# A change to a kernel

A Trainium2 kernel in Tile. Each change is traced through the code before it is run; then its result is given, and at the end why.

## The inputs

From the reference program:

~~~python
D_MODEL = 1024
BATCH = 1
SEQ = 128
DEPTH = 1
DEC_BATCH = 1
DEC_SEQ = 1024
PAST_LEN = 128
GRID_W = 64
MIX_WIDTH = D_MODEL
LRU_WIDTH = MIX_WIDTH // 2
LRU_BLOCKS = 8
LRU_BLOCK_W = LRU_WIDTH // LRU_BLOCKS
LRU_CONV_WIDTH = 4
LRU_CONV_PAD_LEFT = 2
LRU_C = 8.0
RET_WIDTH = MIX_WIDTH - LRU_WIDTH
RET_HEADS = 4
RET_HEAD_DIM = RET_WIDTH // RET_HEADS
RET_CHUNK = 128
IN_WIDTH = 2 * LRU_WIDTH + 4 * RET_WIDTH
FFN_HIDDEN = ((8 * D_MODEL // 3 + 127) // 128) * 128
FFN_CONV_WIDTH = 3
N_MOD = 6
EPS = 1e-6
kernel_name = 'hymba_rglru_retention_convffn_dit_step'
~~~

The reference program's inputs, by name, type and shape:

~~~text
x_prompt: float32 [1, 128, 1024]
x_sample: float32 [1, 1024, 1024]
state_lru_fw: float32 [1, 1, 512]
state_lru_bw: float32 [1, 1, 512]
state_ret_fw: float32 [1, 1, 4, 128, 128]
state_ret_bw: float32 [1, 1, 4, 128, 128]
c: float32 [1, 1024]
c_ctx: float32 [1024]
norm1_w: float32 [1, 1024]
w_mod: float32 [1, 1024, 6144]
b_mod: float32 [1, 6144]
w_in: float32 [1, 1024, 3072]
lru_conv_w: float32 [1, 4, 512]
lru_conv_b: float32 [1, 512]
lru_wa_fw: float32 [1, 8, 64, 64]
lru_ba_fw: float32 [1, 512]
lru_wx_fw: float32 [1, 8, 64, 64]
lru_bx_fw: float32 [1, 512]
lru_lambda_fw: float32 [1, 512]
lru_wa_bw: float32 [1, 8, 64, 64]
lru_ba_bw: float32 [1, 512]
lru_wx_bw: float32 [1, 8, 64, 64]
lru_bx_bw: float32 [1, 512]
lru_lambda_bw: float32 [1, 512]
ret_decay_fw: float32 [1, 4]
ret_decay_bw: float32 [1, 4]
ret_gn_w: float32 [1, 512]
w_out: float32 [1, 1024, 1024]
norm2_w: float32 [1, 1024]
ffn_w_gate: float32 [1, 1024, 2816]
ffn_w_up: float32 [1, 1024, 2816]
ffn_conv_w: float32 [1, 3, 3, 2816]
ffn_conv_b: float32 [1, 2816]
ffn_w_down: float32 [1, 2816, 1024]
final_norm_w: float32 [1024]
~~~

## The kernel

This version passes the check below. Parts that the changes do not touch are left out, as marked.

~~~python
import numpy as np
import concourse.bass as bass
import concourse.tile as tile
from concourse import mybir
F32 = mybir.dt.float32
F32R = mybir.dt.float32r
BF16 = mybir.dt.bfloat16
AF = mybir.ActivationFunctionType
ALU = mybir.AluOpType
MUL, ADD, SUB = ALU.mult, ALU.add, ALU.subtract
D = 1024
T = 1152
NB = 3
BW = 384
NT = 9
KD = 8
LW = 512
FH = 2816
NF = 22
EPS = 1e-6
U = T
# ... lines 22 to 33 stand in the diff
        self.v, self.i = views, -1
    def __call__(self):
        self.i += 1
        return self.v[self.i % len(self.v)]
def body(tc, I, O):
    nc = tc.nc
    V, S, G, PE, Q = nc.vector, nc.scalar, nc.gpsimd, nc.tensor, nc.sync
    from contextlib import ExitStack
    ctx = ExitStack()
    with ctx:
# ... lines 44 to 47 left out
        dp = ctx.enter_context(tc.tile_pool(name="dp", bufs=1, space=bass.MemoryType.DRAM))
        ps = pp.tile([128, 8, 512], F32, name="ps")
        ysc = dp.tile([NT, KD, 128, 128], F32, name="ysc")
        x2sc = dp.tile([NT, 128, D], F32, name="x2sc")
        rvec = dp.tile([2, 4, 128], F32, name="rvec")
        tvec = dp.tile([4, 256], F32, name="tvec")
        mrow = dp.tile([2, 2, D], F32, name="mrow")
        def new(n):
            uid[0] += 1
            return cp_.tile([128, n], F32, name="c%d" % uid[0])
        uid = [0]
        ident, par = new(128), new(NP)
        silu_c, Ac1, Bc1, Ac2, Bc2 = (new(16) for _ in range(5))
# ... lines 61 to 67 stand in the diff
            return wp.tile([128, 1024], F32R, name="wh", tag="wh", bufs=3)
        def wl():
            return wp.tile([128, 1024], F32R, name="wl", tag="wl", bufs=3)
        def wg():
            return wp.tile([128, 1024], F32, name="wg", tag="g", bufs=2)
        def wt():
            return wp.tile([128, 1024], F32, name="wt", tag="wt", bufs=2)
        def ht_(n=U, dt=F32R, name="h"):
            return hp.tile([128, n], dt, name=name, tag="h")
        pj = tc.tile_pool(name="pj", bufs=1)
        pq = pj.__enter__()
        def u_(name, n=U, dt=F32):
            return pq.tile([128, n], dt, name=name, tag="u", bufs=NU)
        def t_(name, n, bufs):
# ... lines 82 to 89 stand in the diff
            return ps[:, b0:b0 + NB, 0:BW]
        gb = Rot([0, 3])
        sbk = Rot([6, 7])
        def mm(out, l, r, start, stop):
            PE.matmul(out, l, r, start=start, stop=stop, skip_group_check=True)
        after = None
        def prep(src, n=1024, new=None):
            with tc.high_priority(offset=PREP):
                raw, h, l = (a()[:, :n] for a in new or (wr, wh, wl))
                with tc.issue_after(after) if after else ExitStack():
                    Q.dma_start(raw, src)
# ... lines 101 to 113 stand in the diff
            S.dma_start(row, I["crow"][:, c * D:(c + 1) * D])
            S.activation(row, row, AF.Silu)
            G.partition_broadcast(dst, row)
# ... lines 117 to 141 stand in the diff
        def x_norm(t):
            ss, rs = stat[:, t:t + 1], stat[:, 16 + t:17 + t]
            if t < DSQ:
                S.activation(mj(), xt[t], AF.Square, accum_out=ss)
            else:
                V.scalar_tensor_tensor(mj(), xt[t], 1.0, xt[t], MUL, MUL, accum_out=ss)
            V.tensor_scalar(ss, ss, 1.0 / D, EPS, MUL, ADD)
            G.tensor_tensor(rs, ss, mh[:, 0:1], ALU.pow)
            if t < XS:
                V.tensor_scalar(xt[t], xt[t], rs, None, MUL)
            else:
# ... lines 153 to 161 stand in the diff
            na, y, s, s2, p = (sm[:, 16 * i:16 * i + 16] for i in range(1, 6))
            V.tensor_scalar(na, lamdec, -1.0, None, MUL)
            V.tensor_tensor(na, na, lamdec, ALU.min)
            G.tensor_tensor(y, ecol[:, 0:16], na, ALU.pow)
            V.tensor_scalar(s, y, 2.0, None, ADD)
# ... lines 167 to 170 left out
            for n in (13, 11, 9, 7, 5, 3):
                V.scalar_tensor_tensor(p, p, 1.0 / n, s2, ADD, MUL)
            V.scalar_tensor_tensor(p, p, 1.0, s, ADD, MUL)
            V.tensor_scalar(na, lamdec, -1.0, 0.0, MUL, ALU.max)
            V.scalar_tensor_tensor(p, p, 2.0, na, MUL, ADD)
            V.tensor_scalar(negsp, p[:, 0:8], -8.0, None, MUL)
            V.tensor_scalar(halfsp, p[:, 0:8], 4.0, None, MUL)
            return p
# ... lines 179 to 277 stand in the diff
        V.tensor_copy(vec[:, 8:12], rcol[:, 0:4])
        V.tensor_copy(vec[:, 12:16], rcol[:, 16:20])
        b = sbk()
        PE.transpose(ps[0:16, b, 0:128], vec, ident)
        vrow = t_("so", 128, 1)
        V.tensor_copy(vrow[0:16, :], ps[0:16, b, 0:128])
        for i in range(2):
            Q.dma_start(tvec[:, i * 128:(i + 1) * 128], vrow[4 * i:4 * i + 4, :])
            Q.dma_start(rvec[i], vrow[8 + 4 * i:12 + 4 * i, :])
        def mtile(i, kind, c):
            if i in early:
                return early[i]
# ... lines 290 to 300 stand in the diff
                v = gcol[:, 8 * c:8 * c + 8]
                V.tensor_tensor(v, v, pc(P_BG + 8 * g, 8), ADD)
            b = sbk()
            PE.transpose(ps[0:16, b, 0:128], gcol, ident)
            S.activation(grow[0:16, 0:128], ps[0:16, b, 0:128], AF.Copy)
            Q.dma_start(mrow[g].rearrange("c (k n) -> (c k) n", n=128), grow[0:16, 0:128])
        todo = [(m, k) for m in (1, 2, 3) for k in range(KD)]
        def mod_step():
            if not todo:
                return
            m, k = todo.pop(0)
            with tc.high_priority(offset=PREP):
                mod_bg(m, k, (Bc2, Ac2, gcol)[m - 1], crow, mj(), wg(), True)
            if m == 1:
# ... lines 315 to 322 stand in the diff
            cw = [pc(P_CW + 4 * j + c) for j in range(4)]
            for j in (0, 1, 3):
                for lo, hi in ((0, 128), (128, T)):
                    s, e = (lo + 2 - j, hi) if j < 2 else (lo, hi - 1)
                    V.scalar_tensor_tensor(xc[:, s:e], lx[:, s + j - 2:e + j - 2], cw[j], xc[:, s:e], MUL, ADD)
            xh, xl = u_("xh", dt=F32R), u_("xl", dt=F32R)
            S.activation(xh, xc, AF.Copy)
            V.tensor_tensor(xl, xc, xh.bitcast(F32), SUB)
            yield
            gw = [a.rearrange("p (g m) -> p g m", m=128) for a in wgt]
            def gate(i, dst):
                g = gb()
                gemm_T(g, (gw[0][:, i, :], gw[1][:, i, :]), [xh], [xl])
                S.activation(b3(dst), psg(g), AF.Sigmoid, bias=pc(P_GB + 4 * i + c))
            bufs = []
            for d in range(2):
                bufs.append((u_("P"), u_("Q")))
# ... lines 340 to 342 left out
            for d in range(2):
                P, Qq = bufs[d]
                Tt = u_("T")
                ns, hs = negsp[:, 4 * d + c:4 * d + c + 1], halfsp[:, 4 * d + c:4 * d + c + 1]
                h0 = pc(P_H0 + 4 * d + c)
                S.activation(Tt, P, AF.Tanh, scale=hs)
                S.activation(P, P, AF.Exp, scale=ns)
                V.tensor_tensor(Qq, Qq, xc, MUL)
                V.scalar_tensor_tensor(Tt, P, 1.0, Tt, ADD, MUL)
                V.scalar_tensor_tensor(P, Tt, 2.0, Tt, SUB, MUL)
                S.activation(P, P, AF.Sqrt, scale=-1.0)
                V.tensor_scalar(Tt, Tt, -1.0, 1.0, MUL, ADD)
                V.tensor_tensor(Qq, Qq, P, MUL)
                if d == 0:
                    V.tensor_tensor_scan(P[:, 0:128], Tt[:, 0:128], Qq[:, 0:128], 0.0, MUL, ADD)
                    V.tensor_tensor_scan(P[:, 128:], Tt[:, 128:], Qq[:, 128:], h0, MUL, ADD)
                    V.tensor_copy(nlru[:, c:c + 1], P[:, 0:1])
                else:
                    V.tensor_tensor_scan(P[:, 0:128][:, ::-1], Tt[:, 0:128][:, ::-1], Qq[:, 0:128][:, ::-1],
                                         0.0, MUL, ADD)
                    V.tensor_tensor_scan(P[:, 128:][:, ::-1], Tt[:, 128:][:, ::-1], Qq[:, 128:][:, ::-1],
                                         h0, MUL, ADD)
                    V.tensor_copy(nlru[:, 4 + c:5 + c], P[:, 127:128])
            Pf, Pb = bufs[0][0], bufs[1][0]
            V.tensor_tensor(Pf, Pf, Pb, ADD)
            yield
            gl, = mtile(4 + c, "l", c)
            V.tensor_tensor(Pf, Pf, gl, MUL)
            Q.dma_start(ysc[:, 2 * c].rearrange("t p i -> p t i"), Pf.rearrange("p (t i) -> p t i", i=128))
            yield
        def ret(h):
            RK, = mtile(12 + h, "k", h)
# ... lines 375 to 381 stand in the diff
            for i in range(2):
                Q.dma_start(msk[:, 128 * (i + 1):128 * (i + 2)], rvec[i, h:h + 1].to_broadcast([128, 128]))
            mT, hf, hb = (msk[:, i * 128:(i + 1) * 128] for i in range(3))
# ... lines 385 to 418 stand in the diff
            RG, = mtile(20 + h, "g", h)
            yield
            for blk in range(3):
                b = sbk()
                for i in range(3):
                    t = 3 * blk + i
                    mm(ps[:, b, i * 128:(i + 1) * 128], tl(RK, t), tl(RQ, t), True, True)
                am, qf, qb = t_("am", BW, 1), t_("qf", BW, 1), t_("qb", BW, 1)
                r3 = lambda v: v.rearrange("p (c n) -> p c n", n=128)
                V.tensor_tensor(r3(am), r3(ps[:, b, 0:BW]), bc(mT[:, ::-1]), MUL)
                qs = RQ[:, blk * BW:(blk + 1) * BW]
# ... lines 430 to 436 stand in the diff
                    o = ps[:, bo, i * 128:(i + 1) * 128]
# ... lines 438 to 458 stand in the diff
                for i in range(3):
                    st = bnst[:, 6 * i:6 * i + 6]
                    V.bn_stats(st, ps[:, bo, i * 128:(i + 1) * 128])
                    V.bn_aggr(bnag[:, 2 * i:2 * i + 2], st)
                var, rstd = gsc[:, 0:3], gsc[:, 3:6]
                V.tensor_scalar(var, ag[:, :, 1], EPS, None, ADD)
                G.tensor_tensor(rstd, var, mh[:, 0:3], ALU.pow)
                for i in range(3):
                    V.tensor_scalar(tl(on, i), ps[:, bo, i * 128:(i + 1) * 128], bnag[:, 2 * i:2 * i + 1],
                                    rstd[:, i:i + 1], SUB, MUL)
                b = sbk()
                for i in range(3):
                    PE.transpose(ps[:, b, i * 128:(i + 1) * 128], tl(on, i), ident)
                sl = slice(blk * BW, (blk + 1) * BW)
                V.scalar_tensor_tensor(RG[:, sl], ps[:, b, 0:BW], pc(P_GN + h), RG[:, sl], MUL, MUL)
# ... lines 474 to 490 stand in the diff
        h2 = [fp.tile([128, KD, U], F32R, name="h2%d" % i) for i in range(2)]
        h2h, h2l = ([v[:, k, :] for k in range(KD)] for v in h2)
        woh = [ht_(D, name="woh") for _ in range(KD)]
        wol = [ht_(D, name="wol") for _ in range(KD)]
        Y = {}
        def y_load(t, part):
            if part == 0:
                Y[t] = (wh(), wl())
            y, (h, l) = wr(), Y[t]
            sl = slice(0, 768) if part == 0 else slice(768, 1024)
            ks = slice(0, 6) if part == 0 else slice(6, 8)
            Q.dma_start(y[:, sl].rearrange("p (k i) -> p k i", i=128), ysc[t, ks].rearrange("k p i -> p k i"))
            S.activation(h[:, sl], y[:, sl], AF.Copy)
            V.tensor_tensor(l[:, sl], y[:, sl], h[:, sl].bitcast(F32), SUB)
        def wo_prep(k):
            raw = wr()
            Q.dma_start(raw, I["wout"][k])
            S.activation(woh[k], raw, AF.Copy)
            G.tensor_tensor(wol[k], raw, woh[k].bitcast(F32), SUB)
        def nat(pair, xh, xl, w_h, w_l, first, last, hs=(0, 1)):
            for h in hs:
                for i, (a, w) in enumerate(((xh, w_h), (xh, w_l), (xl, w_h))):
                    mm(ps[:, pair + h, :], a, w[:, h * 512:(h + 1) * 512], first and i == 0, last and i == 2)
        def y_mm(t, k, pair):
            h, l = Y[t]
            sl = slice(k * 128, (k + 1) * 128)
            nat(pair, h[:, sl], l[:, sl], woh[k], wol[k], k == 0, k == KD - 1)
        def post(t, pair):
            xv = wr()
            Q.dma_start(xv, I["x"][t * 128:(t + 1) * 128])
            tm = wt()
            c = 0 if t == 0 else 1
            V.tensor_tensor(tm.rearrange("p (h n) -> p h n", h=2), ps[:, pair:pair + 2, :],
                            g1[c].rearrange("p (h n) -> p h n", h=2), MUL)
            V.tensor_tensor(xv, xv, tm, ADD)
            Q.dma_start(x2sc[t], xv)
            ss, rs = stat[:, t:t + 1], stat[:, 16 + t:17 + t]
            S.activation(tm, xv, AF.Square, accum_out=ss)
# ... lines 529 to 531 left out
            ht = fp.tile([128, KD, 128], F32, name="ht", tag="ht")
            for q in range(2):
# ... lines 534 to 537 left out
                for i in range(4):
                    k = 4 * q + i
                    S.activation(ht[:, k], ps[:, b, i * 128:(i + 1) * 128], AF.Identity,
                                 bias=Bc2[:, 8 * c + k:8 * c + k + 1], scale=Ac2[:, 8 * c + k:8 * c + k + 1])
# ... lines 542 to 571 left out
        acc = [ht_(D, F32, "acc") for t in range(NT)]
        A = [(ht_(name="ah"), ht_(name="al")) for _ in range(2)]
        gr, cvs = ht_(dt=F32, name="gr"), [ht_(dt=F32, name="cva") for _ in range(2)]
        rs3 = lambda v: v[:, 128:].rearrange("p (r c) -> p r c", c=64)
        def ffn_gate(n):
            cva = cvs[n % 2]
            w = prep(I["wffn"][n, 0])
            g = 0
            gemm_T(g, w, h2h, h2l)
            S.activation(b3(cva), psg(g), AF.Identity, bias=pc(P_FB + n), scale=pc(P_FW + 9 * n + 4))
            S.activation(b3(gr), psg(g), AF.Copy)
            gs, cs = rs3(gr), rs3(cva)
            for j in range(9):
                dr, dc = j // 3 - 1, j % 3 - 1
                if dr == 0 and dc == 0:
                    continue
                wt = pc(P_FW + 9 * n + j)
                rl, rh, cl, ch = max(0, -dr), 16 - max(0, dr), max(0, -dc), 64 - max(0, dc)
                o = cs[:, rl:rh, cl:ch]
                V.scalar_tensor_tensor(o, gs[:, rl + dr:rh + dr, cl + dc:ch + dc], wt, o, MUL, ADD)
                if dr == 0:
                    o = cva[:, max(0, -dc):128 - max(0, dc)]
                    V.scalar_tensor_tensor(o, gr[:, max(0, dc):128 - max(0, -dc)], wt, o, MUL, ADD)
            S.activation(cva, cva, AF.Gelu_apprx_tanh)
        def ffn_up(n):
            cva = cvs[n % 2]
            w = prep(I["wffn"][n, 1])
            g = 3
            gemm_T(g, w, h2h, h2l)
            with tc.high_priority(offset=150):
                V.tensor_tensor(b3(cva), b3(cva), psg(g), MUL)
            ah, al = A[n % 2] if n < NF - 1 else (h2h[0], h2l[0])
            S.activation(ah, cva, AF.Copy)
            V.tensor_tensor(al, cva, ah.bitcast(F32), SUB)
            return ah, al
        pf = Rot([6, 3, 0, 6, 3, 6, 0, 6, 0])
        AA = {}
        def down_mm(t, pair, n, w, first, last, hs=(0, 1)):
            ah, al = AA[n]
            sl = slice(t * 128, (t + 1) * 128)
            nat(pair, ah[:, sl], al[:, sl], w[0], w[1], first, last, hs)
        def hv(v):
            return v.rearrange("p (h n) -> p h n", h=2)
        def ffn_down(n):
            w = prep(I["wdown"][n])
            for t in range(NT):
                pair = pf()
                down_mm(t, pair, n, w, True, True)
                if n == 0:
                    V.tensor_copy(hv(acc[t]), ps[:, pair:pair + 2, :])
                else:
# ... lines 623 to 679 stand in the diff
    col = lambda a, n: np.asarray(a).reshape(n, 128).T
    d = {}
    d["x"] = np.concatenate([f["x_prompt"][0], f["x_sample"][0]], 0)
    par = np.zeros((128, NP), np.float32)
    def put(o, a):
        par[:, o:o + a.shape[1]] = a
    put(P_N1, col(f["norm1_w"][0], 8))
    put(P_N2, col(f["norm2_w"][0], 8))
    put(P_CW, col(f["lru_conv_w"][0], 16))
    put(P_CB, col(f["lru_conv_b"][0], 4))
    for i, n in enumerate(("lru_ba_fw", "lru_bx_fw", "lru_ba_bw", "lru_bx_bw")):
        put(P_GB + 4 * i, col(f[n][0], 4))
    for i, s in enumerate(("fw", "bw")):
# ... lines 693 to 696 left out
    bm = f["b_mod"][0].reshape(6, D)
    for i, m in enumerate((1, 0, 3, 4)):
        put(P_BM + 8 * i, col(bm[m], 8))
    put(P_FW, f["ffn_conv_w"][0].reshape(9, NF, 128).transpose(2, 1, 0).reshape(128, 9 * NF))
    put(P_FB, col(f["ffn_conv_b"][0], NF))
# ... lines 702 to 705 left out
    for i, m in enumerate((2, 5)):
        put(P_BG + 8 * i, col(bm[m], 8))
    put(P_C, np.stack([col(f["c_ctx"], 8), col(f["c"][0], 8)], 2).reshape(128, 16))
    d["par"] = par
    d["ident"] = np.eye(128, dtype=np.float32)
    wm = f["w_mod"][0].reshape(D, 6, 8, 128).transpose(1, 2, 3, 0)
    d["wm"] = wm[[1, 3, 4, 2, 5]]
    d["wms"] = f["w_mod"][0].reshape(8, 128, 6, 8, 128)[:, :, 0].transpose(2, 1, 0, 3).reshape(8, 128, 1024)
    d["wms"] = np.stack([wm[0][k] if k in DVE_SHIFT else d["wms"][k] for k in range(8)])
    d["crow"] = np.concatenate([f["c_ctx"], f["c"][0]]).reshape(1, 2 * D)
    d["win"] = f["w_in"][0].reshape(8, 128, 24, 128).transpose(2, 1, 0, 3).reshape(24, 128, 1024)
    d["wfirst"] = d["win"][list(FIRST)].reshape(4, 128, 4, 2, 128).transpose(2, 1, 3, 0, 4).reshape(4, 128, 1024)
    wg = np.zeros((4, 128, 4, 128), np.float32)
# ... lines 719 to 731 left out
def kernel(**inputs):
# ... lines 733 to 736 left out
    I = {n: nc.dram_tensor("in_" + n, a.shape, mybir.dt.from_np(a.dtype), kind="ExternalInput").ap()
         for n, a in arrays.items()}
    O = {n: nc.dram_tensor("out_" + n, s, F32, kind="ExternalOutput").ap() for n, s in _OUTS.items()}
# ... lines 740 to 746 left out
~~~

## The check

Each version is built for the chip and then run in the instruction-level simulator with its race detector on. The run must end, and the outputs must be finite and agree with the reference within bounds. A version can fail by a data race, a semaphore race, a deadlock, NaN or inf, wrong values, a read of memory that it has not written, or a refusal by the build. The simulator fills memory that was never written with NaN and refuses most reads of bytes that still belong to an earlier tile. Tile gives a tile its slot at its first write; tiles of one tag take their slots in the order in which the code first writes them, while other ready work may be reordered; a deadlock over slots is found when the kernel is built. The race detector takes semaphore waits and drains, with what follows from them, as order. Queue order serves between TensorE's matmuls and transposes, except in the row-tile case below; on another engine it does not order a compute instruction's write after an earlier compute instruction's read, whatever the distance. It also counts as data races, when nothing orders them, two engines on one PSUM bank and 32-partition quadrant, reads included; two matmuls from different row tiles of one tiling mode into one bank and quadrant; and two Pool instructions in which different Q7 cores both read or both write the same 16 partitions, the cores being counted from each operand's start partition. A wait on an engine's compute instruction covers its earlier compute instructions. Most reads of SBUF or PSUM bytes last written under another tensor's name are refused, padding included.

## Change 1, to the kernel above

~~~diff
--- before.py
+++ after.py
@@ -22,12 +22,17 @@
 P_N1, P_N2, P_CW, P_CB, P_GB, P_LAM, P_H0, P_GN = 0, 8, 16, 32, 36, 52, 385, 68
 P_BM, P_FW, P_FB, P_NE, P_DL, P_C, P_BG = 72, 104, 302, 324, 352, 353, 369
 NP = 393
-AFTER = 'm7'
-SEQ = 'w0 m1 m2 w1 m3 m4 w2 m5 w3 m6 x3 x4 m7 x5'
-RC, XS, BA = (0, 1), 9, True
+AFTER = 'x2'
+SEQ = 'm0 x4 x5 w0 m1 m2 w1 m3 x6 m4 w2 m5 m6 w3 m7 e x7 x8 x0 x1 x2'
+RC, XS, BO = (1, 6), 9, (1, 2, 0)
 WARM, NU, DSQ, M0 = 12, 14, 9, 6
-DVE_SHIFT = (1, 4, 6)
-ORDER = ['LRLRRLRLRR', 'LRLLRRRRRL', 'LRRLLRRRLR', 'LRRRRRRLLL']
+XN, HLP, C0, CD, ET = ((0, 6), (1, 3)), (2, 1, 1), 8, 1, 5
+PA, PB = (), (6,7)
+SHL = {(0, 4): (0,), (0, 5): (1,), (0, 6): (2,), (0, 7): (3,), (1, 0): (4,), (1, 1): (5,), (1, 2): (6,), (1, 3): (7,)}
+TORD = (1, 2, 3, 0, 4, 5, 6, 7, 8)
+DVE_SHIFT = (0, 1, 2, 3, 4, 5, 6, 7)
+ORDER = ("L0 R0 L0 R0 R0 L0 R0 R0 L0 R0 L1 R1 R1 L1 R1 R1 L1 R1 R1 L1 "
+         "R2 R2 L2 R2 R2 L2 R2 R2 L2 R3 R3 R3 R3 L3 R3 R3 L3 L2 L3 L3")
 FIRST = (0, 12, 16, 8)
 class Rot:
     def __init__(self, views):
@@ -61,7 +66,7 @@
         rcol, ecol = new(28), new(28)
         negsp, halfsp = new(8), new(8)
         stat, mh = new(32), new(8)
-        nlru, b1c, gcol = new(8), new(16), new(16)
+        nlru, b1c, gcol, mc = new(8), new(16), new(16), new(56)
         def wr():
             return wp.tile([128, 1024], F32, name="wr", tag="wr", bufs=4)
         def wh():
@@ -82,8 +87,8 @@
             return pq.tile([128, n], F32, name=name, tag=name, bufs=bufs)
         def pc(o, n=1):
             return par[:, o:o + n]
-        hh = [ht_(name="hh") for _ in range(KD)]
-        hl = [ht_(name="hl") for _ in range(KD)]
+        hh = [ht_(U + 2, name="hh") for _ in range(KD)]
+        hl = [ht_(U + 2, name="hl") for _ in range(KD)]
         def b3(v):
             return v.rearrange("p (b n) -> p b n", b=NB)
         def psg(b0):
@@ -101,13 +106,16 @@
                 S.activation(h, raw, AF.Copy)
                 G.tensor_tensor(l, raw, h.bitcast(F32), SUB)
             return h, l
-        def gemm_T(b0, w, xh, xl, blks=(0, 1, 2), ks=None):
+        def cols(b, shift):
+            return slice(b * BW, (b + 1) * BW) if not shift else slice(0 if b == 0 else 2 + b * BW, 2 + (b + 1) * BW)
+        def gemm_T(b0, w, xh, xl, shift=False):
             h, l = (a.rearrange("p (k m) -> p k m", m=128) for a in w)
             nk = len(xh)
-            for k in ks or range(nk):
+            for k in range(nk):
                 for i, (a, x) in enumerate(((h, xh), (h, xl), (l, xh))):
-                    for j, b in enumerate(blks):
-                        mm(ps[:, b0 + j, :BW], a[:, k, :], x[k][:, b * BW:(b + 1) * BW],
+                    for b in range(NB):
+                        o = slice(2 if shift and b else 0, BW + 2 if shift else BW)
+                        mm(ps[:, b0 + b, o], a[:, k, :], x[k][:, cols(b, shift)],
                            k == 0 and i == 0, k == nk - 1 and i == 2)
         def silu_row(c, dst, new):
             row = new()[0:1, :]
@@ -117,25 +125,24 @@
             return dst
         xt, msc, msh = {}, {}, {}
         def x_load(t):
-            xt[t] = wg() if t < 2 else wr() if t == 2 else u_("xt", D)
+            n = len(xt)
+            xt[t] = u_("xt", D) if 3 <= n < 6 or n == 8 else wg() if n % 6 < 2 else wr()
             return Q.dma_start(xt[t], I["x"][t * 128:(t + 1) * 128])
         def mod_load(k):
-            msc[k], msh[k] = u_("msc", D), u_("msh", D)
-            Q.dma_start(msc[k], I["wm"][0, k])
-            return Q.dma_start(msh[k], I["wms"][k])
+            msc[k] = u_("msc", D)
+            return Q.dma_start(msc[k], I["wm"][0, k])
+        def shift_load(k):
+            msh[k] = wr()
+            return S.dma_start(msh[k], I["wms"][k])
         crow = [wt() for c in range(2)]
         zero = t_("msk", BW, 1)
         V.memset(zero, 0.0)
         for _ in range(WARM):
             mm(ps[:, 0, :BW], zero[:, 0:128], zero, True, True)
         S.dma_start(par, I["par"])
-        for c in range(2):
-            silu_row(c, crow[c], lambda: u_("row", D))
+        silu_row(1, crow[1], lambda: u_("row", D))
         S.dma_start(ident, I["ident"])
-        x_load(0)
-        mod_load(0)
-        x_load(1)
-        x_load(2)
+        x_load(3 * BO[0])
         V.memset(ecol, float(np.e))
         V.memset(mh, -0.5)
         S.activation(silu_c, pc(P_C, 16), AF.Silu)
@@ -153,9 +160,6 @@
                 S.activation(xt[t], xt[t], AF.Copy, scale=rs)
         def mj():
             return pq.tile([128, D], BF16, name="mj")
-        with tc.high_priority(offset=300):
-            for t in range(3):
-                x_norm(t)
         def decays():
             sm = t_("am", BW, 1)
             lamdec = pc(P_LAM, 16)
@@ -179,99 +183,132 @@
         p = decays()
         def cond(v, k):
             return v.rearrange("p (c k) -> p c k", c=2)[:, :, k]
-        def mod_dot(dst, k, raw, rows, junk, pin=False):
-            for c in range(2):
-                i = V.scalar_tensor_tensor(junk if c == 0 else raw, raw, 1.0, rows[c], MUL, MUL,
+        def mod_dot(dst, k, raw, rows, junk, pin=False, cs=(1, 0), pool=()):
+            for c in cs:
+                if c in pool:
+                    G.tensor_tensor(raw, raw, rows[c], MUL)
+                    S.activation(raw, raw, AF.Copy, accum_out=dst[:, 8 * c + k:8 * c + k + 1])
+                    continue
+                i = V.scalar_tensor_tensor(junk if c == 1 else raw, raw, 1.0, rows[c], MUL, MUL,
                                            accum_out=dst[:, 8 * c + k:8 * c + k + 1])
-                if pin and c == 0:
+                if pin and c == 1:
                     tc.keep_in_program_order(i)
         V.tensor_scalar(b1c[:, 0:8], pc(P_BM, 8), 1.0, None, ADD)
         V.tensor_scalar(b1c[:, 8:16], pc(P_BM + 24, 8), 1.0, None, ADD)
         tb4 = Rot([4, 5, 6, 7])
-        def front(k, blk):
-            if blk == 0 and k not in DVE_SHIFT:
+        def scale(k, c):
+            mod_dot(Ac1, k, msc[k], crow, mj(), cs=(c,), pool=(0,) if k in PA else ())
+            a = Ac1[:, 8 * c + k:8 * c + k + 1]
+            V.tensor_scalar(a, a, b1c[:, k:k + 1], pc(P_N1 + k), ADD, MUL)
+        def shift(k):
+            if k in DVE_SHIFT:
+                mod_dot(Bc1, k, msh[k], crow, mj(), pool=(0,) if k in PB else ())
+                sh = cond(Bc1, k)
+            else:
                 b = tb4()
                 for j in range(KD):
                     mm(ps[0:2, b, 0:128], silu_c[:, 2 * j:2 * j + 2], msh[k][:, j * 128:(j + 1) * 128], j == 0, j == 7)
                 row = t_("sf", 128, 2)
                 S.activation(row[0:2, :], ps[0:2, b, 0:128], AF.Copy)
-            if blk == 0:
-                mod_dot(Ac1, k, msc[k], crow, mj())
-                V.tensor_scalar(cond(Ac1, k), cond(Ac1, k), b1c[:, k:k + 1], pc(P_N1 + k), ADD, MUL)
-                if k in DVE_SHIFT:
-                    mod_dot(Bc1, k, msh[k], crow, mj())
+                b = tb4()
+                PE.transpose(ps[:, b, 0:2], row[0:2, :], ident[0:2, 0:2])
+                sh = ps[:, b, 0:2]
+            bm = pc(P_BM + 8 + k)
+            S.activation(hh[k][:, 0:2], sh, AF.Identity, bias=bm)
+            V.scalar_tensor_tensor(hl[k][:, 0:2], sh, bm, hh[k][:, 0:2].bitcast(F32), ADD, SUB)
+        def front(k, i):
+            blk = BO[i]
+            if i == 0:
+                scale(k, 1)
             bt = tb4()
-            for i in range(3):
-                PE.transpose(ps[:, bt, i * 128:(i + 1) * 128], xt[3 * blk + i][:, k * 128:(k + 1) * 128], ident)
-            if blk == 0:
-                sh = cond(Bc1, k)
-                if k not in DVE_SHIFT:
-                    b = tb4()
-                    PE.transpose(ps[:, b, 0:2], row[0:2, :], ident[0:2, 0:2])
-                    sh = ps[:, b, 0:2]
-                if BA:
-                    S.activation(cond(Bc1, k), sh, AF.Identity, bias=pc(P_BM + 8 + k))
+            for j in range(3):
+                PE.transpose(ps[:, bt, j * 128:(j + 1) * 128], xt[3 * blk + j][:, k * 128:(k + 1) * 128], ident)
+            o = 2 + blk * BW
+            for c, lo, hi in ((0, 0, 128), (1, 128, BW)) if blk == 0 else ((1, 0, BW),):
+                sc = Ac1[:, 8 * c + k:8 * c + k + 1]
+                h = hh[k][:, o + lo:o + hi]
+                a = S.activation(h, ps[:, bt, lo:hi], AF.Copy, scale=sc)
+                with tc.issue_after(a.ins):
+                    for j in SHL.get((i, k), ()):
+                        shift_load(j)
+                if (k % 2 if HLP[i] == 2 else HLP[i]):
+                    if c == 0 or blk:
+                        th = t_("kb", BW, 2)
+                    S.activation(th[:, lo:hi], ps[:, bt, lo:hi], AF.Copy, scale=sc)
+                    G.tensor_tensor(hl[k][:, o + lo:o + hi], th[:, lo:hi], h.bitcast(F32), SUB)
                 else:
-                    V.tensor_scalar(cond(Bc1, k), sh, pc(P_BM + 8 + k), None, ADD)
-            th = t_("kb", BW, 2)
-            o = blk * BW
-            for c, lo, hi in ((0, 0, 128), (1, 128, BW)) if blk == 0 else ((1, 0, BW),):
-                be, sc = (v[:, 8 * c + k:8 * c + k + 1] for v in (Bc1, Ac1))
-                S.activation(hh[k][:, o + lo:o + hi], ps[:, bt, lo:hi], AF.Identity, bias=be, scale=sc)
-                if blk == 0:
-                    S.activation(th[:, lo:hi], ps[:, bt, lo:hi], AF.Identity, bias=be, scale=sc)
-                else:
-                    V.tensor_scalar(th[:, lo:hi], ps[:, bt, lo:hi], sc, be, MUL, ADD)
-            sl = slice(o, o + BW)
-            (G if blk == 0 else V).tensor_tensor(hl[k][:, sl], th, hh[k][:, sl].bitcast(F32), SUB)
-        def m_evac(kind, c, dst):
-            def f(src, lo, hi):
-                d = b3(dst[0])[:, lo:hi]
-                if kind == "x":
-                    S.activation(d, src, AF.Identity, bias=pc(P_CB + c), scale=pc(P_CW + 8 + c))
-                    S.activation(b3(dst[1])[:, lo:hi], src, AF.Copy)
-                elif kind == "k":
-                    S.activation(d, src, AF.Copy, scale=128.0 ** -0.5)
-                else:
-                    S.activation(d, src, {"l": AF.Gelu_apprx_tanh, "g": AF.Silu}.get(kind, AF.Copy))
-            return f
+                    V.scalar_tensor_tensor(hl[k][:, o + lo:o + hi], ps[:, bt, lo:hi], sc, h.bitcast(F32), MUL, SUB)
+            if i == 0 and k == ET:
+                for dst in [d for v in early.values() for d in v]:
+                    V.tensor_copy(dst[:, 0:1], Ac1[:, 8 + k:9 + k])
+            if i == 0 and 0 <= k - CD < C0:
+                scale(k - CD, 0)
+            if i == 1:
+                if k >= C0:
+                    scale(k, 0)
+                shift(k)
+        def m_const(i, kind, c, src):
+            d = mc[:, 2 * i:2 * i + 2]
+            S.activation(d, src, AF.Copy, scale=128.0 ** -0.5 if kind == "k" else 1.0)
+            if kind != "x":
+                return [d]
+            e = mc[:, 48 + 2 * c:50 + 2 * c]
+            V.tensor_scalar(e, d, pc(P_CW + 8 + c), pc(P_CB + c), MUL, ADD)
+            return [e, d]
+        def m_func(kind, c):
+            f = {"l": AF.Gelu_apprx_tanh, "g": AF.Silu}.get(kind, AF.Identity)
+            sc = 128.0 ** -0.5 if kind == "k" else 1.0
+            return ((f, pc(P_CW + 8 + c)), (f, 1.0)) if kind == "x" else ((f, sc),)
         PREP = 0
         wf = []
         def wf_load(p):
             wf.append(prep(I["wfirst"][p], new=None if p < 3 else [lambda dt=dt: u_("wf", D, dt) for dt in (F32, F32R, F32R)]))
         def gemm_first(k, blk):
             h, l = (v.rearrange("p (k j m) -> p k j m", k=2, j=4)[:, k % 2] for v in wf[k // 2])
-            sl = slice(blk * BW, (blk + 1) * BW)
+            sl = cols(blk, True)
             for j in range(4):
                 for i, (w, x) in enumerate(((h, hh), (h, hl), (l, hh))):
-                    mm(ps[:, j, :BW], w[:, j], x[k][:, sl], k == 0 and i == 0, k == KD - 1 and i == 2)
+                    mm(ps[:, j, 2 if blk else 0:BW + 2], w[:, j], x[k][:, sl], k == 0 and i == 0, k == KD - 1 and i == 2)
+        early = {}
         for a in SEQ.split():
-            ld = {"w": wf_load, "m": mod_load, "x": x_load}[a[0]](int(a[1]))
+            if a == "e":
+                for i, kind in zip(FIRST, "xkvq"):
+                    early[i] = [u_(kind + "0") for _ in range(2 if kind == "x" else 1)]
+                continue
+            ld = {"w": wf_load, "m": mod_load, "s": shift_load, "x": x_load}[a[0]](int(a[1]))
             after = ld.ins if a == AFTER else after
+        with tc.high_priority(offset=300):
+            for j in range(3):
+                x_norm(3 * BO[0] + j)
         front(0, 0)
-        early = {}
-        for blk in range(3):
+        silu_row(0, crow[0], lambda: u_("row", D))
+        evac = []
+        for n, blk in enumerate(BO):
             for k in range(KD):
                 if k < KD - 1:
-                    front(k + 1, blk)
-                elif blk < 2:
-                    front(0, blk + 1)
+                    front(k + 1, n)
+                elif n < 2:
+                    front(0, n + 1)
                 gemm_first(k, blk)
-                if (blk, k) == (0, 6):
-                    for t in range(3, NT):
-                        if t not in xt:
-                            x_load(t)
-                        x_norm(t)
-                if (blk, k) == RC:
+                if (n, k) in XN:
+                    for j in range(3):
+                        x_norm(3 * BO[n + 1] + j)
+                if (n, k) == RC:
                     ne = pc(P_NE, 28).rearrange("p (i h) -> p i h", h=4)
                     rc = rcol.rearrange("p (i h) -> p i h", h=4)
                     V.scalar_tensor_tensor(rc[:, 0:3], ne[:, 0:3], -1.0, p[:, None, 8:12].to_broadcast([128, 3, 4]), MUL, MUL)
                     V.scalar_tensor_tensor(rc[:, 3:7], ne[:, 3:7], -1.0, p[:, None, 12:16].to_broadcast([128, 4, 4]), MUL, MUL)
-                    G.tensor_tensor(rcol, ecol, rcol, ALU.pow)
+                    tc.keep_in_program_order(G.tensor_tensor(rcol, ecol, rcol, ALU.pow))
             for j, (i, kind) in enumerate(zip(FIRST, "xkvq")):
-                if blk == 0:
-                    early[i] = [u_(kind + "0") for _ in range(2 if kind == "x" else 1)]
-                m_evac(kind, 0, early[i])(ps[:, j:j + 1, :BW], blk, blk + 1)
+                cs = m_const(i, kind, 0, ps[:, j, 0:2]) if blk == 0 else None
+                for e, (dst, (f, sc)) in enumerate(zip(early[i], m_func(kind, 0))):
+                    if blk:
+                        ev = S.activation(dst[:, blk * BW:(blk + 1) * BW], ps[:, j, 2:BW + 2], AF.Copy, scale=sc)
+                    else:
+                        S.activation(dst[:, 0:128], ps[:, j, 2:130], f, bias=cs[e][:, 0:1], scale=sc)
+                        S.activation(dst[:, 128:BW], ps[:, j, 130:BW + 2], f, bias=cs[e][:, 1:2], scale=sc)
+                        V.tensor_scalar(dst[:, BW:], dst[:, BW:], cs[e][:, 1:2], None, ADD)
+            evac.append(ev.ins)
         vec = t_("sf", 128, 2)[:, 0:16]
         V.tensor_scalar(vec[:, 0:4], rcol[:, 4:8], pc(P_DL), None, ADD)
         V.tensor_copy(vec[:, 4:8], rcol[:, 12:16])
@@ -290,11 +327,15 @@
             dst = [u_(kind) for _ in range(2 if kind == "x" else 1)]
             w = prep(I["win"][i])
             g = gb()
-            gemm_T(g, w, hh, hl)
-            m_evac(kind, c, dst)(psg(g), 0, 3)
+            gemm_T(g, w, hh, hl, True)
+            cs = m_const(i, kind, c, ps[:, g, 0:2])
+            for e, (d, (f, sc)) in enumerate(zip(dst, m_func(kind, c))):
+                S.activation(b3(d), ps[:, g:g + NB, 2:BW + 2], f, bias=cs[e][:, 1:2], scale=sc)
+                S.activation(d[:, 0:128], ps[:, g, 2:130], f, bias=cs[e][:, 0:1], scale=sc)
             return dst
         def mod_bg(m, k, dst, rows, junk, raw, pin=False):
-            Q.dma_start(raw, I["wm"][m, k])
+            with tc.issue_after(after) if after and m < 4 else ExitStack():
+                Q.dma_start(raw, I["wm"][m, k])
             mod_dot(dst, k, raw, rows, junk, pin)
         def mod_gate(g, grow):
             for c in range(2):
@@ -315,8 +356,6 @@
                 V.tensor_scalar(cond(Bc2, k), cond(Bc2, k), pc(P_BM + 16 + k), None, ADD)
             elif m == 2:
                 V.tensor_scalar(cond(Ac2, k), cond(Ac2, k), b1c[:, 8 + k:9 + k], pc(P_N2 + k), ADD, MUL)
-            elif k == 7:
-                mod_gate(0, t_("so", 128, 1))
         def lru(c):
             wgt = prep(I["wgate"][c], 512)
             xc, lx = mtile(c, "x", c)
@@ -375,7 +414,7 @@
             yield
             RV, = mtile(16 + h, "v", h)
             yield
-            RKF, RVN, RSB = (u_(n) for n in ("rkf", "rvn", "rsb"))
+            RVN, RSB, RSF = (u_(n) for n in ("rvn", "rsb", "rsf"))
             msk = t_("msk", BW, 1)
             tv = tvec[h:h + 1, :]
             Q.dma_start(msk[:, 0:128], bass.AP(tensor=tv.tensor, offset=tv.offset, ap=[[1, 128], [1, 128]]))
@@ -385,34 +424,46 @@
             bc = lambda a: a[:, None, :].to_broadcast([128, 3, 128])
             tf, tb = rcol[:, 4 + h:5 + h], rcol[:, 20 + h:21 + h]
             gf, gbk = rcol[:, 8 + h:9 + h], rcol[:, 24 + h:25 + h]
-            SB = RSB.rearrange("p (c e) -> p c e", e=128)
+            SB, SF = (v[:, 0:1024].rearrange("p (c e) -> p c e", e=128) for v in (RSB, RSF))
             Q.dma_start(SB[:, 7], I["sret"][1, h])
-            sf = t_("sf", 128, 2)
-            Q.dma_start(sf, I["sret"][0, h])
+            Q.dma_start(SF[:, 0], I["sret"][0, h])
             tl = lambda v, t: v[:, t * 128:(t + 1) * 128]
             for blk in (2, 1, 0):
                 b = sbk()
                 for i in range(3):
                     PE.transpose(ps[:, b, i * 128:(i + 1) * 128], tl(RK, 3 * blk + i), ident)
-                kb = t_("kb", BW, 2)
+                kb, kf = t_("kb", BW, 2), t_("qf", BW, 1)
                 S.activation(kb, ps[:, b, 0:BW], AF.Copy, scale=tb)
-                S.activation(RKF[:, blk * BW:(blk + 1) * BW], ps[:, b, 0:BW], AF.Copy, scale=tf)
+                S.activation(kf, ps[:, b, 0:BW], AF.Copy, scale=tf)
                 b = sbk()
                 for i in range(3):
                     PE.transpose(ps[:, b, i * 128:(i + 1) * 128], tl(RV, 3 * blk + i), ident)
                 S.activation(RVN[:, blk * BW:(blk + 1) * BW], ps[:, b, 0:BW], AF.Copy)
-                for t in (3 * blk + 2, 3 * blk + 1, 3 * blk):
-                    c = t - 1
-                    if c == 0:
-                        continue
-                    b = sbk()
-                    mm(ps[:, b, 0:128], tl(kb, t % 3), tl(RVN, t), True, True)
+                ts = range(3 * blk, min(3 * blk + 3, 8))
+                bb, bf = sbk(), sbk()
+                for i in range(3):
+                    if 3 * blk + i != 1:
+                        mm(ps[:, bb, i * 128:(i + 1) * 128], tl(kb, i), tl(RVN, 3 * blk + i), True, True)
+                for t in ts:
+                    mm(ps[:, bf, t % 3 * 128:t % 3 * 128 + 128], tl(kf, t % 3), tl(RVN, t), True, True)
+                for i in (2, 1, 0):
+                    c = 3 * blk + i - 1
+                    kv = ps[:, bb, i * 128:(i + 1) * 128]
                     if c > 0:
-                        V.scalar_tensor_tensor(SB[:, c - 1], SB[:, c], gbk, ps[:, b, 0:128], MUL, ADD)
-                    else:
+                        V.scalar_tensor_tensor(SB[:, c - 1], SB[:, c], gbk, kv, MUL, ADD)
+                    elif c < 0:
                         so = t_("so", 128, 1)
-                        V.tensor_copy(so, ps[:, b, 0:128])
+                        V.tensor_copy(so, kv)
                         Q.dma_start(O["nret_bw"][h], so)
+                lo = max(ts[0], 1)
+                S.activation(SF[:, lo:ts[-1] + 1], ps[:, bf, lo % 3 * 128:(ts[-1] % 3 + 1) * 128].rearrange(
+                    "p (c e) -> p c e", e=128), AF.Copy)
+                if blk == 0:
+                    so = t_("so", 128, 1)
+                    S.activation(so, ps[:, bf, 0:128], AF.Copy)
+                    Q.dma_start(O["nret_fw"][h], so)
+            for c in range(7):
+                V.scalar_tensor_tensor(SF[:, c + 1], SF[:, c], gf, SF[:, c + 1], MUL, ADD)
             yield
             RQ, = mtile(8 + h, "q", h)
             yield
@@ -430,7 +481,6 @@
                 V.tensor_tensor(r3(qf), r3(qs), bc(hf), MUL)
                 V.tensor_tensor(r3(qb), r3(qs), bc(hb), MUL)
                 bo = sbk()
-                bk = None
                 for i in range(3):
                     t = 3 * blk + i
                     c = t - 1
@@ -438,21 +488,7 @@
                     mm(o, tl(am, i), tl(RVN, t), True, c < 0)
                     if c >= 0:
                         mm(o, tl(qb, i), SB[:, c], False, False)
-                        mm(o, tl(qf, i), sf, False, True)
-                    if c == 7:
-                        continue
-                    if bk is None:
-                        bk = sbk()
-                    kv = ps[:, bk, i * 128:(i + 1) * 128]
-                    mm(kv, tl(RKF, t), tl(RVN, t), True, True)
-                    if c >= 0:
-                        s_new = t_("sf", 128, 2)
-                        V.scalar_tensor_tensor(s_new, sf, gf, kv, MUL, ADD)
-                        sf = s_new
-                    else:
-                        so = t_("so", 128, 1)
-                        V.tensor_copy(so, kv)
-                        Q.dma_start(O["nret_fw"][h], so)
+                        mm(o, tl(qf, i), SF[:, c], False, True)
                 on = t_("kb", BW, 2)
                 bnst, bnag, gsc = t_("bnst", 18, 2), t_("bnag", 6, 2), t_("gsc", 6, 2)
                 ag = bnag.rearrange("p (c n) -> p c n", n=2)
@@ -474,17 +510,17 @@
                 Q.dma_start(ysc[3 * blk:3 * blk + 3, 2 * h + 1].rearrange("t p i -> p t i"),
                             RG[:, sl].rearrange("p (t i) -> p t i", i=128))
             yield
-        for c in range(4):
-            L, R = lru(c), ret(c)
-            PREP = 500 if c else 100
-            for i, g in enumerate(ORDER[c]):
-                next(L if g == "L" else R)
-                if 10 * c + i >= M0:
-                    mod_step()
-                if 4 not in early:
-                    early[4] = mtile(4, "l", 0)
+        gens = {"LR"[i] + str(c): f(c) for c in range(4) for i, f in enumerate((lru, ret))}
+        for i, g in enumerate(ORDER.split()):
+            PREP = 500 if i >= 10 else 100
+            next(gens[g])
+            if i >= M0:
+                mod_step()
+            if 4 not in early:
+                early[4] = mtile(4, "l", 0)
         assert not todo
         Q.dma_start(O["nlru"], nlru)
+        mod_gate(0, t_("so", 128, 1))
         g1 = [wg(), wg()]
         pj.__exit__(None, None, None)
         fp = ctx.enter_context(tc.tile_pool(name="fp", bufs=1))
@@ -623,57 +659,79 @@
                     with tc.high_priority(offset=150):
                         V.tensor_tensor(hv(acc[t]), hv(acc[t]), ps[:, pair:pair + 2, :], ADD)
         ffn_gate(0)
-        for n in range(NF):
+        AA[0] = ffn_up(0)
+        ffn_gate(1)
+        ffn_down(0)
+        ffn_gate(2)
+        AA[1] = ffn_up(1)
+        for n in range(2, NF):
             if n + 1 < NF:
                 ffn_gate(n + 1)
-            if 0 < n < NF - 2:
+            if n < NF - 2:
                 ffn_down(n - 1)
             AA[n] = ffn_up(n)
-            if n == 1:
+            if n == 2:
                 crow2 = [silu_row(c, wt(), wr) for c in range(2)]
-            if 2 <= n < 10:
-                mod_bg(4, n - 2, gcol, crow2, fp.tile([128, D], BF16, name="mj2", tag="ht"), wr())
-            if n == 10:
+            if 3 <= n < 11:
+                mod_bg(4, n - 3, gcol, crow2, fp.tile([128, D], BF16, name="mj2", tag="ht"), wr())
+            if n == 11:
                 mod_gate(1, wt())
                 g2 = [wg(), wg()]
                 for c in range(2):
                     Q.dma_start(g2[c], mrow[1, c:c + 1].to_broadcast([128, D]))
         fnw = wt()
         Q.dma_start(fnw, I["fnw"].to_broadcast([128, D]))
-        last = [prep(I["wdown"][n]) for n in range(NF - 3, NF)]
-        def out_tile(t, halves):
-            c = 0 if t == 0 else 1
+        def last_prep(n, h, l, fold):
+            raw = wr()
+            Q.dma_start(raw, I["wdown"][n])
+            if fold:
+                V.tensor_tensor(raw, raw, g2[1], MUL)
+            S.activation(h, raw, AF.Copy)
+            (G if fold else V).tensor_tensor(l, raw, h.bitcast(F32), SUB)
+            return h, l
+        def x2_add(t):
+            x2 = wr()
+            Q.dma_start(x2, x2sc[t])
+            G.tensor_tensor(acc[t], acc[t], g2[0 if t == 0 else 1], MUL)
+            G.tensor_tensor(acc[t], acc[t], x2, ADD)
+        def out_tile(t, w):
             pair = pf()
-            w = D // halves
+            halves = 1 if t < NT - 1 else 2
             ss, rs = stat[:, t:t + 1], stat[:, 16 + t:17 + t]
             part = stat[:, 30:32]
             for h in range(halves):
                 for i in range(3):
-                    down_mm(t, pair, NF - 3 + i, last[i], i == 0, i == 2, (0, 1) if halves == 1 else (h,))
-                sl = slice(h * w, (h + 1) * w)
+                    down_mm(t, pair, NF - 3 + i, w[i], i == 0, i == 2, (0, 1) if halves == 1 else (h,))
+                sl = slice(0, D) if halves == 1 else slice(h * 512, (h + 1) * 512)
                 p = ps[:, pair:pair + 2, :] if halves == 1 else ps[:, pair + h:pair + h + 1, :]
                 v = lambda a: a[:, sl].rearrange("p (h n) -> p h n", n=512)
-                tm = wr()
                 with tc.high_priority(offset=150):
-                    V.tensor_tensor(v(tm), p, v(g2[c]), MUL)
-                V.tensor_tensor(acc[t][:, sl], acc[t][:, sl], tm[:, sl], ADD)
-                S.activation(tm[:, sl], acc[t][:, sl], AF.Square, accum_out=ss if halves == 1 else part[:, h:h + 1])
+                    if t == 0:
+                        tm = wr()
+                        V.tensor_tensor(v(tm), p, v(g2[0]), MUL)
+                        V.tensor_tensor(acc[t], acc[t], tm, ADD)
+                    else:
+                        V.tensor_tensor(v(acc[t]), v(acc[t]), p, ADD)
+                S.activation(cvs[0][:, sl], acc[t][:, sl], AF.Square,
+                             accum_out=ss if halves == 1 else part[:, h:h + 1])
             if halves > 1:
                 V.tensor_tensor(ss, part[:, 0:1], part[:, 1:2], ADD)
             V.tensor_scalar(ss, ss, 1.0 / D, EPS, MUL, ADD)
             G.tensor_tensor(rs, ss, mh[:, 0:1], ALU.pow)
             dst = O["yp"] if t == 0 else O["ys"][(t - 1) * 128:t * 128]
             for h in range(halves):
-                sl = slice(h * w, (h + 1) * w)
+                sl = slice(0, D) if halves == 1 else slice(h * 512, (h + 1) * 512)
                 V.scalar_tensor_tensor(acc[t][:, sl], acc[t][:, sl], rs, fnw[:, sl], MUL, MUL)
                 Q.dma_start(dst[:, sl], acc[t][:, sl])
-        for t in range(NT):
-            x2 = wr()
-            Q.dma_start(x2, x2sc[t])
-            G.tensor_tensor(acc[t], acc[t], g2[0 if t == 0 else 1], MUL)
-            G.tensor_tensor(acc[t], acc[t], x2, ADD)
-        for t in range(NT):
-            out_tile(t, 1 if t < NT - 1 else 2)
+        last = [last_prep(n, wh(), wl(), True) for n in range(NF - 3, NF)]
+        tiles = TORD
+        for t in tiles[:4]:
+            x2_add(t)
+        last0 = [last_prep(NF - 3 + i, h2h[1 + i][:, :D], h2l[1 + i][:, :D], False) for i in range(3)]
+        for t in tiles[4:]:
+            x2_add(t)
+        for t in tiles:
+            out_tile(t, last if t else last0)
 _OUTS = {"yp": (128, D), "ys": (1024, D), "nlru": (128, 8), "nret_fw": (4, 128, 128), "nret_bw": (4, 128, 128)}
 def _pack(inputs):
     f = {k: np.asarray(v, dtype=np.asarray(v).dtype) for k, v in inputs.items()}
~~~

### Trace

1. Hunks in order.
   - Constants: `BO = (1, 2, 0)`, `C0, CD, ET = 8, 1, 5`, `DVE_SHIFT` covers all eight k, and `ORDER` becomes one list.
   - `mc` (56 columns) is added. `hh`/`hl` grow to 1154 columns.
   - `gemm_T` gets shifted columns (386 in block 0).
   - `x_load`, `mod_load` and `shift_load` redistribute tags `u`, `g`, `wr`.
   - `mod_dot` gets `cs` and `pool`. `scale(k, c)` and `shift(k)` replace the joint computation of `Ac1` and `Bc1`, and `front` is rewritten.
   - `m_const`/`m_func` replace `m_evac`. Early tiles are touched at `ET`.
   - `mtile`, `mod_bg` and the place of `mod_gate(0)` change.
   - `ret` keeps forward states in `RSF`, and its PSUM reads are batched.
   - `ORDER` is driven through `gens`.
   - The FFN loop is skewed. The tail folds `g2` into the last down weights.

2. Shifted GEMM shapes. `cols(0, True)` is 0:386 and the output slice is 0:386. For b=1 the source is 386:770 and the output 2:386, 384 wide. For b=2 the source is 770:1154, which ends exactly at U+2. 386 fp32 fit a 512-column bank. Each bank gets its own start at k=0, i=0, so a group's bits are cleared once per bank. The shapes hold.

3. Constants in `mc`. The index 2*i reaches 46:48 for i=23, and 48+2c reaches 54:56. For "x", the bias is shift·cw + cb and the scale is cw, which equals cw·(psum+shift)+cb. For "k", both psum and the constant carry 128^-0.5. Early blocks 1 and 2 are copied without a bias; after block 0, `V.tensor_scalar(dst[:, BW:], dst[:, BW:], cs[e][:, 1:2], None, ADD)` adds it. The algebra agrees.

4. Are hh[:, 0:2] written before block 0 reads them? `shift(k)` runs under `if i == 1:`, for k=0..7. Block 0 is pass n=2. `S.activation(hh[k][:, 0:2], sh, ...)` and the matching `hl` write come earlier in the code, so this question is settled.

5. Tag `u`, 14 slots, by first write: row1, msc0, 1, 2, 3, x6, msc4, 5, 6, three wf tiles, msc7, x7. That makes 14. x8 takes row1's slot and x2 takes the raw wf slot. The 17th tile is row0, which `crow[0]` needs. Does everything that could release a slot need `crow[0]`? Every msc whose `scale(k, 0)` is called does. The x6..x8 tiles are released by pass 1's fronts, which read only the c=1 column of `Ac1`, so no cycle closes through them. The release of msc7 depends on who calls `scale(7, ...)`, which leads to the next step.

6. Who writes each column of `Ac1`? In `front`, `if i == 0: scale(k, 1)` covers columns 8..15 for k=0..7. The c=0 columns come from two lines.
   - `if i == 0 and 0 <= k - CD < C0: scale(k - CD, 0)`, with CD=1 and C0=8. First trip, k=0: k-CD=-1, no call. k=1: `scale(0, 0)`. k=4: `scale(3, 0)`. Last trip, k=7: `scale(6, 0)`.
   - `if i == 1: if k >= C0: scale(k, 0)`. k runs 0..7 and C0 is 8, so it is never called.

   Could `front` be called with k=8? The driver calls `front(0, 0)`, then `front(k + 1, n)` only when k < 7, then `front(0, n + 1)`. The largest k is 7. Hence `scale(7, 0)` is never called.

7. Does anything else write `Ac1[:, 7:8]`? `Ac1` comes from `new(16)` with no memset. In the printed code only `mod_dot(Ac1, ...)` inside `scale`, and the `tensor_scalar` behind it, write it. The `ET` touch reads column 13 (8+5). `mod_step` writes `Bc2`, `Ac2` and `gcol`. The removed line `mod_dot(Ac1, k, msc[k], crow, mj())` used to do both conditions, and its replacement leaves column 7 out. No printed line closes this.

8. Who reads it? `front(7, 2)` has blk=BO[2]=0, so its loop includes (0, 0, 128). There `sc = Ac1[:, 8 * c + k:8 * c + k + 1]` is `Ac1[:, 7:8]`. `S.activation(h, ps[:, bt, lo:hi], AF.Copy, scale=sc)` reads it as a per-partition scale on all 128 partitions. HLP[2]=1, so the `th` activation reads it too. The bytes belong to a persistent constant tile and were never written, so they hold the simulator's NaN fill. If execution went on, hh[7] columns 2:130 would be NaN, and the GEMMs would carry it into every projection of prompt tile 0.

9. Correction to step 5: msc7 has only `scale(7, 1)` as a user, so its slot is free for row0 without `crow[0]`. That strengthens the absence of a slot cycle. In tag `wr`, shift loads 4..7 wait for `shift(0..3)`, which need `crow[0]`; that is now obtainable. The early tiles then take slots from msc0 and later ones.

10. `ORDER` counts: L0 4 and R0 6; L1 4 and R1 6; L2 3+1 and R2 6; L3 4 and R3 6. They match the old 4 and 6 per head, 40 in all. i≥6 gives 34 chances for 24 `todo` items, so the assert holds.

11. `ret`. SF[:, 0] is loaded by DMA. Block 2 has ts=6,7 and writes SF 6:8; block 1 writes 3:6; block 0 writes 1:3. The recurrence runs c=0..6 and gives SF[c+1]=gf·SF[c]+kv. The bb column for t=1 is skipped, and c==0 takes neither branch, so it is not read.

12. FFN. `ffn_down(0)` is called before the loop, then n=2..19 gives downs 1..18, and the tail takes 19, 20, 21. AA[19] sits in A[1], AA[20] in A[0] and AA[21] in h2h[0]. `last0` uses h2h[1..3] after the last `ffn_up`. Nothing is missing.

13. Weighing. The unwritten `Ac1[:, 7:8]` is read on every schedule, because no instruction that writes it exists. No printed line gives an earlier build refusal or slot cycle. The primary event is a read of never-written memory. NaN downstream is its consequence, and could be the form in which the run reports it. The forecast is that the run fails at `front(7, 2)` on the unwritten scale.

Verdict before the run: it reads memory that it has not written, or goes out of bounds (chance of passing: 3 in 100).

### Result

The version read memory that it had not written, or went out of bounds.

~~~text
RuntimeError: Attempt to read data for sbuf tensor c4_78 (id: 9) accessed memory that's uninitialized
~~~

## Trying a fix

Steps 6 to 8 found it. In the message c4 is `Ac1`, the fourth tile from `new`; column 7 has no writer because `C0` of 8 rules out `scale(7, 0)`. With `C0 = 7` the existing `if k >= C0:` branch supplies it before pass 2, after `crow[0]` is made.

~~~diff
--- before.py
+++ after.py
@@ -27,5 +27,5 @@
 RC, XS, BO = (1, 6), 9, (1, 2, 0)
 WARM, NU, DSQ, M0 = 12, 14, 9, 6
-XN, HLP, C0, CD, ET = ((0, 6), (1, 3)), (2, 1, 1), 8, 1, 5
+XN, HLP, C0, CD, ET = ((0, 6), (1, 3)), (2, 1, 1), 7, 1, 5
 PA, PB = (), (6,7)
 SHL = {(0, 4): (0,), (0, 5): (1,), (0, 6): (2,), (0, 7): (3,), (1, 0): (4,), (1, 1): (5,), (1, 2): (6,), (1, 3): (7,)}
~~~

Pass 0 still scales k = 0 to 6 for c = 0, and `front(7, 1)` now scales 7 before `front(7, 2)` reads it. The new risk is in tag `u`: msc7 then waits for `crow[0]`, so row0 can no longer take its slot. Row0 can take that of x6, which pass 1's transposes free without `crow[0]`, provided columns of `Ac1` are tracked apart. A slot cycle or a hidden later fault remains possible, but a pass is likelier. Chance of passing: 77 in 100.

The patched version passed the check.

The run confirms that, with `scale(7, 0)` called, every column of `Ac1` is written before it is read, and that the build finds no slot cycle though msc7 now waits for `crow[0]`. Which slot row0 then took is not shown, and the patched version was not run on a chip. The patch cures the fault and keeps the change, giving up only msc7's early release. Widening the guard to `k >= C0 - CD` would serve as well.

## Why change 1 failed

The rule is that the bytes an activation reads as its per-partition scale must be written before they are read; it is the check's. Before the change, `front` computed both conditions of `Ac1` for each k in one joint `mod_dot` when `blk == 0`, so no column could be left out. By the code a chip would also be harmed (not run): it would scale channel block 7 of the prompt tile by leftover bytes.

The trace in hindsight. Step 6 decided it, by running the `k - CD` and `k >= C0` guards over k=0 to 7; steps 7 and 8 closed the writers and the reader. Recounts agree: 14 slots of tag `u` filled up to x7 with row0 the 17th tile, 40 entries in `ORDER` with 34 left for 24 `todo` items, and downs 1 to 18 in the loop. The first result settles the slot doubt of steps 5 and 9 for the failing version: its build found no slot deadlock, since the simulator ran far enough to report a read. Step 9's early release of msc7 goes with the fault, and the patched version builds without it.

To carry over. When one per-index computation is split between passes by offset and threshold constants, list the indices each guard admits over the real loop range and check that together they cover every column read later.
